# A change to a kernel

A Trainium2 kernel in raw Bass. Each change is traced through the code before it is run; then its result is given, and at the end why.

## The inputs

From the reference program:

~~~python
D_MODEL = 1024
BATCH = 1
SEQ = 512
DEPTH = 1
MEM_LEN = 256
HG_HEADS = 4
HG_DK = 128
HG_DV = 128
HG_WIDTH = HG_HEADS * HG_DV
HG_CHUNK = 64
SG_GROUPS = 4
SG_DIM = 128
SG_WIDTH = SG_GROUPS * SG_DIM
SG_CHUNK = 128
MIX_WIDTH = HG_WIDTH + SG_WIDTH
IN_WIDTH = 4 * HG_WIDTH + 2 * SG_WIDTH
X_HEADS = 4
X_HEAD_DIM = D_MODEL // X_HEADS
D_FF = 2816
ALPHA = (2.0 * DEPTH) ** 0.25
BETA = (8.0 * DEPTH) ** -0.25
LN_EPS = 1e-5
HEAD_DIM = 64
N_Q_HEADS = 8
N_KV_HEADS = 2
Q_PER_KV = N_Q_HEADS // N_KV_HEADS
ATTN_WIDTH = N_Q_HEADS * HEAD_DIM
KV_WIDTH = N_KV_HEADS * HEAD_DIM
ROPE_PAIRS = HEAD_DIM // 4
ROPE_THETA = 10000.0
Q_BLOCK = 128
POOL_WINDOWS = (2, 4, 8, 16)
N_POOL_GROUPS = len(POOL_WINDOWS)
POOL_WIDTH = D_MODEL - ATTN_WIDTH
POOL_GROUP_DIM = POOL_WIDTH // N_POOL_GROUPS
MIX_WIDTH_2 = ATTN_WIDTH + POOL_WIDTH
IN_WIDTH_2 = ATTN_WIDTH + 2 * KV_WIDTH + POOL_WIDTH
D_FF_2 = ((8 * D_MODEL // 3 + 255) // 256) * 256
GRID_W = 64
EPS = 1e-6
def setup_inputs(seed=0):
    out = dict(first_inputs(seed))
    for name, value in second_inputs(seed + 1).items():
        if name != "x":
            out[name + "_2"] = value
    return out
def setup_inputs(seed=0):
    import zlib
    import numpy as np
    out = dict(_drawn_inputs(seed))
    spreads = {}
    factors = {'ln1_b': 4.378,
     'hg_norm_g': 4.742,
     'sg_ln_g': 6.535,
     'sg_ln_b': 8.0,
     'sg_b_s': 4.916,
     'ln2_b': 5.184,
     'mem_ln_g': 8.0,
     'mem_ln_b': 8.0,
     'ln3_b': 5.337,
     'ln4_b': 5.355,
     'q_norm_g_2': 8.0,
     'k_norm_g_2': 8.0,
     'pool_b_2': 5.959,
     'pool_scale_2': 2.829,
     'norm2_g_2': 3.077}
    for name, (base, spread) in spreads.items():
        noise = np.random.default_rng([zlib.crc32(name.encode()), seed]).standard_normal(out[name].shape)
        drawn = base * np.exp(spread * noise) if base else spread * noise
        out[name] = __import__('jax').numpy.asarray(drawn.astype(out[name].dtype))
    for name, factor in factors.items():
        out[name] = (out[name] * factor).astype(out[name].dtype)
    return out
~~~

## The kernel

This version passes the check below. Parts that the changes do not touch are left out, as marked.

~~~python
from contextlib import ExitStack
import numpy as np
import concourse.bass as bass
from concourse import mybir
F32 = mybir.dt.float32
F32R = mybir.dt.float32r
I32 = mybir.dt.int32
ACT = mybir.ActivationFunctionType
ALU = mybir.AluOpType
AX = mybir.AxisListType
P = 128
T = 512
D = 1024
KD = D // P
# ... lines 15 to 29 left out
RAW = 6
# ... lines 31 to 33 left out
COLS = (slice(0, HALF), slice(HALF, T))
# ... lines 35 to 78 left out
def build(nc, A, out):
    ctx = ExitStack()
    with ctx:
        def sem(name):
            return ctx.enter_context(nc.semaphore(name))
# ... lines 84 to 91 left out
        bank = [ctx.enter_context(nc.psum_tensor(f"bank{i}", [P, T], F32)) for i in range(8)]
        res = sb("res", [P, KD, T])
        ahi = sb("ahi", [P, KD, T], F32R)
        squares = sb("squares", [P, KD, T], at=top[0])
        alo = sb("alo", [P, KD, T], F32R)
        wraw = sb("wraw", [P, RAW, KD * P])
        wlo = sb("wlo", [P, RAW, KD * P], F32R, at=top[0] - RAW * KD * P * 4)
        whi = sb("whi", [P, 4, KD * P], F32R)
# ... lines 100 to 132 left out
        hhi, hlo = hid[:, :, 0, :], hid[:, :, 1, :]
# ... lines 134 to 207 left out
        phases, blocks = {}, []
# ... lines 209 to 239 left out
        hi_ready = sem("hi_ready")
        lo_pool = sem("lo_by_pool")
        lo_dve = sem("lo_by_dve")
        block_done = sem("block_done")
# ... lines 244 to 248 left out
        act_dve = sem("operand_tile_by_dve")
# ... lines 250 to 254 left out
        class Signal:
            def __init__(self, s, base):
                self.sem, self.base = s, base
            def at(self, n):
                return self.sem, self.base + n
        class NormSignals:
            def __init__(self, s, norms=0, operands=0):
# ... lines 262 to 272 left out
                self.hi = Signal(s["operand_hi"], 16 * operands)
# ... lines 274 to 281 left out
        HALVED = {"ln1": NormSignals(half_sems), "ln3": NormSignals(half_sems, 1, 1), "ln4": NormSignals(half_sems, 2),
# ... lines 283 to 299 left out
        POOL, DVE = 0, 1
        DVE_SPLITS = ("out", "mk", "mv", "xq", "xo", "in2", "out2")
        def lo_owner(b):
            if 0 <= b - phases["in2"].base < 4:
                return POOL
            return DVE if b == 1 or b - phases["in"].base in (4, 5) or (b % 2 and blocks[b][0].name in DVE_SPLITS) else POOL
        LO = {}
        for b in range(len(blocks)):
            own = (lo_pool, lo_dve)[lo_owner(b)]
            LO[b] = own, 1 + sum(x[0] is own for x in LO.values())
        def plain(ph, j):
            return ph.base + j
        def freed(ph, j):
            return plain(ph, j) + 1
        def load_block(eng, ph, j):
            b = ph.base + j
            if b >= RAW:
                eng.wait_ge(block_done, b - RAW + 1)
            src = ph.src(j // 2, j % 2) if ph.kind == "up" else ph.src(j)
            dst = wraw[:, b % RAW, 0:ph.K * P].rearrange("p (k f) -> p k f", f=P)
            eng.dma_start(dst, src).then_inc(raw_ready[b % RAW], 16)
        def wait_raw(eng, b):
            eng.wait_ge(raw_ready[b % RAW], 16 * (b // RAW + 1))
        def wait_hi_slot(eng, b):
            if b >= 4:
                eng.wait_ge(block_done, b - 4 + 1)
        def split_hi(eng, b):
            n = blocks[b][0].K * P
            wait_raw(eng, b)
            wait_hi_slot(eng, b)
            eng.copy(whi[:, b % 4, 0:n], wraw[:, b % RAW, 0:n]).then_inc(hi_ready, 1)
        def split_lo(eng, b):
            n = blocks[b][0].K * P
            eng.wait_ge(hi_ready, b + 1)
            eng.tensor_tensor(wlo[:, b % RAW, 0:n], wraw[:, b % RAW, 0:n], whi[:, b % 4, 0:n],
                              ALU.subtract).then_inc(LO[b][0], 1)
        def act_weights(eng, b):
            if b >= len(blocks):
                return
            split_hi(eng, b)
        def pool_weights(eng, b):
            if b >= len(blocks):
                return
            if lo_owner(b) == POOL:
                split_lo(eng, b)
        def dve_weights(eng, b):
            if b >= len(blocks):
                return
            if lo_owner(b) == DVE:
                split_lo(eng, b)
        def bank_number(ph, j):
            return plain(ph, j) % BANKS
        def wait_bank(eng, ph, j):
            q, b = plain(ph, j), ph.base + j
            if q >= BANKS:
                eng.wait_ge(bank_free, q - BANKS + 1)
        def multiply(eng, ph, j, xhi, xlo, width=T):
            b = ph.base + j
            o = bank_of(ph, j)[:, 0:width]
            eng.wait_ge(hi_ready, b + 1)
            wait_bank(eng, ph, j)
            for k in range(ph.K):
                w = whi[:, b % 4, k * P:(k + 1) * P]
                eng.matmul(o, w, xhi[:, k, :], start=(k == 0), stop=False)
                eng.matmul(o, w, xlo[:, k, :], start=False, stop=False)
            eng.wait_ge(*LO[b])
            for k in range(ph.K):
# ... lines 367 to 384 stand in the diff
                for j in range(2):
                    b = ph.base + j
                    o = bank_of(ph, j)[:, 0:width]
                    eng.matmul(o, whi[:, b % 4, k * P:(k + 1) * P], xhi[:, k, :], start=(n == 0), stop=False)
                    eng.matmul(o, wlo[:, b % RAW, k * P:(k + 1) * P], xhi[:, k, :], start=False, stop=False)
                eng.wait_ge(*ready(n))
                for j in range(2):
                    b = ph.base + j
                    o = bank_of(ph, j)[:, 0:width]
                    mm = eng.matmul(o, whi[:, b % 4, k * P:(k + 1) * P], xlo[:, k, :], start=False, stop=(n == ph.K - 1))
                    if n == ph.K - 1:
                        mm.then_inc(block_done, 1)
        def multiply_hidden(eng, ph, t0):
            eng.wait_ge(hi_ready, ph.base + 2)
            for j in range(2):
                wait_bank(eng, ph, j)
                eng.wait_ge(*LO[ph.base + j])
            for k in range(ph.K):
                eng.wait_ge(hidden_hi, t0 + k + 1)
                for j in range(2):
                    b, o = ph.base + j, bank_of(ph, j)[:, :]
                    eng.matmul(o, whi[:, b % 4, k * P:(k + 1) * P], hhi[:, k, :], start=(k == 0), stop=False)
                    eng.matmul(o, wlo[:, b % RAW, k * P:(k + 1) * P], hhi[:, k, :], start=False, stop=False)
                eng.wait_ge(hidden_ready, t0 + k + 1)
                for j in range(2):
                    b, o = ph.base + j, bank_of(ph, j)[:, :]
                    mm = eng.matmul(o, whi[:, b % 4, k * P:(k + 1) * P], hlo[:, k, :], start=False, stop=(k == ph.K - 1))
                    if k == ph.K - 1:
                        mm.then_inc(block_done, 1)
        def bank_of(ph, j):
            return bank[bank_number(ph, j)]
        def wait_block(eng, ph, j):
            eng.wait_ge(block_done, plain(ph, j) + 1)
        NORMS = {"ln1": (True, V_LN1G, V_LN1B), "ln2": (True, V_LN2G, V_LN2B),
                 "ln3": (True, V_LN3G, V_LN3B), "ln4": (True, V_LN4G, V_LN4B),
                 "rms1": (False, V_N1, None), "rms2": (False, V_N2, None)}
        MAKERS = {"f1": [DVE] * KD, "out": [DVE, POOL] * (KD // 2), "xq": [DVE] * KD, "xo": [DVE] * KD, "out2": [DVE] * KD}
        MEAN_BANK = {"ln2": 6}
        SQ_BANK = {"ln2": 7}
        HALF_MEAN = {norm: (4, 6) for norm in ("ln1", "ln3", "ln4")}
        HALF_SQ = {"ln1": (5, 7), "ln3": (5, 7), "ln4": (5, 7), "rms1": (bank_number(phases["in2"], 2), 4), "rms2": (5, 7)}
# ... lines 426 to 444 left out
        def operand(layer, k):
            n = [0, 0]
            for name, makers in MAKERS.items():
                for i, m in enumerate(makers):
                    n[m] += 1
                    if name == layer and i == k:
                        return (act_pool, act_dve)[m], n[m]
# ... lines 452 to 454 left out
        SUM_STEPS = KD - 2
        s_ident = sem("identity_loaded")
        s_x = [sem(f"x_loaded{i}") for i in range(4)]
        s_mem, s_const, s_vec, s_ws, s_rows = (sem(n) for n in
                                                    ("mem_loaded", "consts_loaded", "vectors_loaded",
                                                     "spatial_loaded", "rows_loaded"))
# ... lines 461 to 466 stand in the diff
        s_wsT = sem("spatial_transposed")
        s_wTz = sem("spatial_zeroed")
        s_wTr = sem("spatial_ready")
        s_out = sem("out_stored")
        s_oT = sem("out_transposed")
        s_ob = sem("out_copied")
# ... lines 473 to 575 left out
        for g, (at, b) in enumerate(((11, 6), (15, 6), (19, 6), (21, 4))):
            if g == SG - 1:
                plan[at] += [("gelu", n) for n in range(3, 8)]
            plan[at] += [("turn", g)]
# ... lines 580 to 620 left out
        def last_block_in(ph, b):
            return max(j for j in range(ph.n) if bank_number(ph, j) == b)
        block = ctx.enter_context(nc.Block())
        @block.sync
        def _(sp):
            def vec_rows(row, ap, n):
# ... lines 627 to 637 stand in the diff
            for row, name in ((V_LN1G, "ln1_g"), (V_LN1B, "ln1_b"), (V_LN2G, "ln2_g"), (V_LN2B, "ln2_b"),
                              (V_MEMG, "mem_ln_g"), (V_MEMB, "mem_ln_b"), (V_LN3G, "ln3_g"), (V_LN3B, "ln3_b"),
                              (V_LN4G, "ln4_g"), (V_LN4B, "ln4_b"), (V_N1, "norm1_g_2"), (V_N2, "norm2_g_2")):
                vec_rows(row, A[name].rearrange("o (k p) -> (o k) p", p=P), KD)
            vec_rows(V_POOLB, A["pool_b_2"][0], 4)
            vec_rows(V_POOLS, A["pool_scale_2"].rearrange("o (k p) -> (o k) p", p=P), 4)
            vec_rows(V_HGN, A["hg_norm_g"], 1)
            vec_rows(V_LB, A["hg_lb_logits"].rearrange("l h d -> (l h) d"), 8)
            for row, name in ((V_QN, "q_norm_g_2"), (V_KN, "k_norm_g_2")):
                for half in range(2):
                    sp.dma_start(vrow[row:row + 1, half * HD:(half + 1) * HD], A[name]).then_inc(s_vec, 16)
            sp.dma_start(cmask[:, 0, :], A["c_masks"][len(LEVELS) + 1]).then_inc(s_const, 16)
            sp.dma_start(wsin[:, :, :], A["sg_w_s"][0].rearrange("g t s -> t g s")).then_inc(s_ws, 16)
            def stream(name):
                ph = phases[name]
                for j in range(4 if ph.base == 0 else 0, ph.n):
                    load_block(sp, ph, j)
            def ffn(name):
                for part in range(len(PARTS)):
                    stream(f"{name}_up{part}")
                    stream(f"{name}_down{part}")
            ffn("f1")
            for j in range(RAW):
                load_block(sp, phases["in"], j)
            wait_block(sp, phases["f1_down2"], KD - 1)
            sp.dma_start(masks[:, :, :], A["c_masks"][0:len(LEVELS) + 1].rearrange("n p f -> p n f")).then_inc(s_masks, 16)
            sp.dma_start(restart[:, :], A["c_restart"].broadcast_to([P, T])).then_inc(s_masks, 16)
            for n, ap in enumerate((A["sg_ln_g"].rearrange("o g c -> o (g c)"), A["sg_ln_b"].rearrange("o g c -> o (g c)"),
                                    A["sg_b_s"].rearrange("o g c -> o (g c)"))):
                sp.dma_start(sgb[:, n, :], ap.broadcast_to([P, T])).then_inc(s_rows, 16)
            for j in range(RAW, 24):
                load_block(sp, phases["in"], j)
            for j in range(4):
                load_block(sp, phases["out"], j)
            sp.wait_ge(*operand("out", KD - 1))
            sp.dma_start(memin[:, :, :], A["mem"][0].rearrange("(n p) d -> p n d", p=P)).then_inc(s_mem, 16)
            for j in range(4, KD):
                load_block(sp, phases["out"], j)
            for name in ("mk", "mv", "xq", "xo"):
                stream(name)
            def tables():
                wait_block(sp, phases["xo"], KD - 1)
                sp.dma_start(rope[:, :, :], A["c_rope"].rearrange("n p t -> p n t")).then_inc(s_rope, 16)
                sp.dma_start(poolw[:, :, :], A["pool_w_2"][0].rearrange("g c d -> c g d")).then_inc(s_rope, 16)
                for n in range(2):
                    load_counts(n)
            def load_counts(n):
                if n >= 2:
                    sp.wait_ge(s_pool, n - 1)
                sp.dma_start(rcnt[:, n % 2, :],
                             A["c_rcnt"][POOL_ORDER[n]:POOL_ORDER[n] + 1, :].broadcast_to([P, T])).then_inc(s_rcn[n % 2], 16)
            ffn("f2")
            tables()
            stream("in2")
            for j in range(4):
                load_block(sp, phases["out2"], j)
            for n in range(2, 4):
                load_counts(n)
            for j in range(4, KD):
                load_block(sp, phases["out2"], j)
            ffn("f3")
            for j in range(KD):
                sp.wait_ge(s_ob, j + 1)
                sp.dma_start(out[0].rearrange("(n p) d -> p n d", p=P)[:, :, j * P:(j + 1) * P],
                             ob[:, j % 2, :, :]).then_inc(s_out, 16)
                sp.wait_ge(s_out, 16 * (j + 1))
        @block.scalar
        def _(act):
            link = linker(act, act_chain)
            def hi_stream(ph, j):
                act_weights(act, ph.base + j + AHEAD)
            def silu_gate(ph, j, t0):
# ... lines 710 to 713 left out
                act.activation(gate[:, tile % 2, :], bank_of(ph, j)[:, :], ACT.Silu).then_inc(gate_done, 1)
            def square_res(j, ph):
# ... lines 716 to 718 left out
                act.activation(square[:, j % 2, :], res[:, j, :], ACT.Square).then_inc(square_done, 1)
            def square_tile(ph, norm, j, h=None):
                s, at = HALVED[norm], slice(0, T) if h is None else COLS[h]
# ... lines 722 to 727 left out
                act.activation(square[:, j % 2, at], res[:, j, at], ACT.Square).then_inc(s.squares.sem, 1)
# ... lines 729 to 741 left out
            def affine(norm, h, k):
# ... lines 743 to 745 left out
                if norm != "ln4":
                    act.activation(ahi[:, k, at], res[:, k, at], ACT.Identity, bias=b, scale=g).then_inc(s.hi.sem, 1)
                act.activation(res[:, k, at], res[:, k, at], ACT.Identity, bias=b, scale=g).then_inc(s.normed.sem, 1)
            def square_normed(h, k):
                s = HALVED["rms1"]
                act.wait_ge(*HALVED["ln4"].normed.at(8 * h + k + 1))
                act.activation(squares[:, k, COLS[h]], res[:, k, COLS[h]], ACT.Square).then_inc(s.squares.sem, 1)
            def cast(norm, h, k):
                s, at = HALVED[norm], COLS[h]
                act.wait_ge(*s.scaled.at(8 * h + k + 1))
                act.copy(ahi[:, k, at], scaled_tile(k)[:, at]).then_inc(s.hi.sem, 1)
# ... lines 757 to 840 left out
            def second_norm(m):
# ... lines 842 to 847 left out
                if m - 1 in LN2_AT:
# ... lines 849 to 851 left out
                    act.activation(ahi[:, k, :], res[:, k, :], ACT.Identity, bias=b, scale=g).then_inc(hi_act, 1)
                    act.activation(res[:, k, :], res[:, k, :], ACT.Identity, bias=b, scale=g).then_inc(normed, 1)
            def ffn(name, last, once=None):
                for part in range(len(PARTS)):
                    ph = phases[f"{name}_up{part}"]
                    t0 = part_tile0(ph.name)
                    for j in range(ph.n):
                        if j % 2 == 0:
                            silu_gate(ph, j, t0)
                        if j or ph.base == 0 or part:
                            hi_stream(ph, j)
                    if once and part == 0:
                        once()
                    ph = phases[f"{name}_down{part}"]
                    if last and part == len(PARTS) - 1:
                        use_logs()
                        last(ph)
# ... lines 869 to 881 stand in the diff
                act.activation(small[:, S_E0:S_E0 + 8], small[:, S_E0:S_E0 + 8], ACT.Exp).then_inc(s_lbe, 1)
            ffn("f1", lambda ph: layer_norm_halves(ph, phases["in"], "ln1"), bound_exps)
            def mixer(kind, n):
                if kind == "forget":
                    wait_in(act, FZ0 + n)
                    link(act.activation(cum[:, n, :], mk[:, n, :], ACT.Sigmoid))
# ... lines 888 to 931 left out
            for n, k in enumerate(OUT_TILES):
# ... lines 933 to 935 left out
                act.copy(ahi[:, k, :], mixed(k)).then_inc(hi_act, 1)
            use_logs()
            for j in range(KD):
# ... lines 939 to 944 left out
                if j == MEM_AT + 1:
                    for k in range(KD):
                        act.wait_ge(s_ma, k + 1)
                        act.copy(mhi[:, k, :], mval[:, k % MVAL, :]).then_inc(s_mh, 1)
# ... lines 949 to 960 left out
            def attended_hi(h):
                for d in range(2):
                    act.wait_ge(s_pv, 2 * h + d + 1)
                    act.copy(ahi[:, 2 * h + d, :], bank[ATTEND_BANK[h] + d][:, :]).then_inc(s_ah, 1)
            def take_turned(h):
# ... lines 966 to 968 left out
                act.copy(pxT[:, h % 2, 1, :], bank[5][:, :]).then_inc(s_pca, 1)
# ... lines 970 to 997 left out
            def prepare(kind, j):
# ... lines 999 to 1005 left out
                elif kind == "stack":
                    act.wait_ge(s_hr, j + 1)
                    for n in range(2):
                        own = slice(HD * n, HD * n + HD)
                        act.copy(sst[own, 2 * (j - 1) + n, :], in2_dst(j)[own, :]).then_inc(s_sth, 1)
                elif kind == "take_k":
                    for g in range(2):
                        act.wait_ge(s_dup, g + 1)
                        act.copy(khi[:, g, :], bank[DUP_BANK[g]][:, :]).then_inc(s_kh, 1)
# ... lines 1015 to 1022 left out
            def take_transposed(h, st):
# ... lines 1024 to 1026 left out
                act.copy(psT[:, h % 2, st, :], bank[3 + st % 2][:, :]).then_inc(s_pca, 1)
            def attended_hi(h):
                if h % 2:
                    act.wait_ge(s_pv, 2 * XH + h + 1)
                    act.copy(ahi[:, h // 2, :], bank[6 + (h // 2) % 2][:, :]).then_inc(s_ah, 1)
            for h in range(QH):
# ... lines 1033 to 1036 left out
                if 0 <= h - POOL_AT - 1 < 4:
                    n = h - POOL_AT - 1
                    act.wait_ge(s_py, n + 1)
                    act.copy(ahi[:, 4 + POOL_ORDER[n], :], po[:, n % 2, :]).then_inc(s_pyh, 1)
# ... lines 1041 to 1049 left out
        def _(pool):
# ... lines 1051 to 1053 left out
            def low(norm, h, k):
                s, at = HALVED[norm], COLS[h]
                if HALF_MAKERS[k] == POOL:
                    pool.wait_ge(*(s.normed if norm in ("ln1", "ln3") else s.hi).at(8 * h + k + 1))
                    src = res[:, k, at] if norm in ("ln1", "ln3") else scaled_tile(k)[:, at]
                    pool.tensor_tensor(alo[:, k, at], src, ahi[:, k, at], ALU.subtract).then_inc(s.lo_pool.sem, 1)
# ... lines 1060 to 1073 left out
            def ffn(name, last):
                for part in range(len(PARTS)):
                    ph = phases[f"{name}_up{part}"]
                    for j in range(ph.n):
                        if j or ph.base == 0 or part:
                            lo_stream(ph, j)
                    ph = phases[f"{name}_down{part}"]
                    if last and part == len(PARTS) - 1:
                        last(ph)
                        return
                    for j in range(KD):
                        lo_stream(ph, j)
# ... lines 1086 to 1091 left out
            def level_args(s):
# ... lines 1093 to 1101 left out
                pool.tensor_tensor(o[:, :, 1, :], b[:, :, 1, :], ref, ALU.subtract).then_inc(s_arg, 1)
# ... lines 1103 to 1116 left out
            for n, k in enumerate(OUT_TILES):
                if by("out", n) == POOL:
                    pool.wait_ge(hi_act, n + 1)
                    pool.tensor_tensor(alo[:, k, :], mixed(k), ahi[:, k, :], ALU.subtract).then_inc(act_pool, 1)
            for j in range(KD):
                lo_stream(phases["out"], j)
                if j == MEM_AT + 1:
                    for k in range(KD):
                        pool.wait_ge(s_mh, k + 1)
                        pool.tensor_tensor(mlo[:, k, :], mval[:, k % MVAL, :], mhi[:, k, :], ALU.subtract).then_inc(s_ml, 1)
# ... lines 1127 to 1133 left out
            for n, g in enumerate(POOL_ORDER):
# ... lines 1135 to 1149 left out
                pool.tensor_tensor(su[:, n, 8:8 + T], src[:, 8:8 + T], su[:, n, 8:8 + T], ALU.subtract).then_inc(s_pool, 1)
# ... lines 1151 to 1153 left out
        def _(dve):
# ... lines 1155 to 1157 left out
            def split_hidden(tile, at):
                dve.wait_ge(value_done, tile + 1)
                dve.tensor_copy(hhi[:, at, :], hval[:, tile % 2, :]).then_inc(hidden_hi, 1)
                dve.wait_ge(hidden_hi, tile + 1)
                dve.tensor_tensor(hlo[:, at, :], hval[:, tile % 2, :], hhi[:, at, :], ALU.subtract).then_inc(hidden_ready, 1)
            def hidden(ph, j, t0, scale):
# ... lines 1164 to 1168 left out
                dve.scalar_tensor_tensor(out=hval[:, tile % 2, :], in0=gate[:, tile % 2, :], scalar=scale,
                                         in1=bank_of(ph, j)[:, :], op0=ALU.mult, op1=ALU.mult).then_inc(value_done, 1)
# ... lines 1171 to 1173 left out
            def add_res(ph, j, scale):
                wait_block(dve, ph, j)
                dve.scalar_tensor_tensor(out=res[:, j, :], in0=res[:, j, :], scalar=scale,
                                         in1=bank_of(ph, j)[:, :], op0=ALU.mult, op1=ALU.add).then_inc(bank_free, 1)
            def add_sums(j):
# ... lines 1179 to 1183 left out
                last = (res[:, 0, :], square[:, 0, :]) if j == 1 else (sum1[:, :], sum2[:, :])
                dve.tensor_tensor(sum1[:, :], last[0], res[:, j, :], ALU.add)
                dve.tensor_tensor(sum2[:, :], last[1], square[:, j % 2, :], ALU.add).then_inc(sums_done, 1)
            def second_norm(m):
                def lo(k):
                    dve.wait_ge(normed, k + 1)
                    dve.tensor_tensor(alo[:, k, :], res[:, k, :], ahi[:, k, :], ALU.subtract).then_inc(act_dve, 1)
# ... lines 1191 to 1195 left out
                if m in LN2_AT:
# ... lines 1197 to 1199 left out
                    dve.tensor_tensor(res[:, k, :], res[:, k, :], square_mean_of("ln2"), ALU.mult).then_inc(scaled, 1)
# ... lines 1201 to 1216 left out
            def sum_tile(norm, j, h=None):
# ... lines 1218 to 1221 left out
                last = (res[:, 0, at], square[:, 0, at]) if j == 1 else (sum1[:, at], sum2[:, at])
                if NORMS[norm][0]:
                    dve.tensor_tensor(sum1[:, at], last[0], res[:, j, at], ALU.add)
                dve.tensor_tensor(sum2[:, at], last[1], square[:, j % 2, at], ALU.add).then_inc(s.sums.sem, 1)
# ... lines 1226 to 1234 left out
            def scale_tile(norm, h, k):
                s, at = HALVED[norm], COLS[h]
                dve.wait_ge(*s.rstd.at(h + 1))
                dve.tensor_tensor(res[:, k, at], res[:, k, at], square_half_mean(norm, h), ALU.mult).then_inc(s.scaled.sem, 1)
# ... lines 1239 to 1250 left out
            def low(norm, h, k):
                s, at = HALVED[norm], COLS[h]
                if HALF_MAKERS[k] == DVE:
                    dve.wait_ge(*(s.normed if norm in ("ln1", "ln3") else s.hi).at(8 * h + k + 1))
                    src = res[:, k, at] if norm in ("ln1", "ln3") else scaled_tile(k)[:, at]
                    dve.tensor_tensor(alo[:, k, at], src, ahi[:, k, at], ALU.subtract).then_inc(s.lo_dve.sem, 1)
# ... lines 1257 to 1271 left out
            def layer_norm_halves(ph, nx, norm, alpha):
# ... lines 1273 to 1287 left out
                low(norm, 0, 2)
# ... lines 1289 to 1293 left out
                low(norm, 0, 4)
                low(norm, 0, 6)
# ... lines 1296 to 1301 left out
                for k in range(2, KD):
                    standardise(norm, 1, k)
                    low(norm, 1, k - 2)
                low(norm, 1, 6)
            def scale_norm_halves(ph, nx, norm, alpha):
# ... lines 1307 to 1309 left out
                low(norm, 0, 0)
# ... lines 1311 to 1315 left out
                low(norm, 0, 2)
# ... lines 1317 to 1321 left out
                low(norm, 0, 4)
# ... lines 1323 to 1325 left out
                low(norm, 0, 6)
                lo_stream(nx, 0)
                for k in range(KD):
                    rescale(norm, 1, k)
                    if k:
                        low(norm, 1, k - 1)
                low(norm, 1, KD - 1)
            def two_norms_halves(ph, nx, alpha):
# ... lines 1334 to 1355 left out
                for k in range(KD):
                    rescale("rms1", 0, k)
                    if k >= 1:
                        low("rms1", 0, k - 1)
                for k in range(2, KD):
                    standardise("ln4", 1, k)
                for k in range(KD):
                    rescale("rms1", 1, k)
                    if k >= 1:
                        low("rms1", 1, k - 1)
            def ffn(name, alpha, scale, last, once=None):
                for part in range(len(PARTS)):
                    ph = phases[f"{name}_up{part}"]
                    t0 = part_tile0(ph.name)
                    for j in range(ph.n):
                        if j % 2:
                            hidden(ph, j, t0, scale)
                        if j or ph.base == 0 or part:
                            lo_stream(ph, j)
                    if once and part == 0:
                        once()
                    ph = phases[f"{name}_down{part}"]
                    if last and part == len(PARTS) - 1:
                        last(ph)
                        return
                    for j in range(KD):
                        add_res(ph, j, alpha if part == 0 else 1.0)
                        lo_stream(ph, j)
                        if part == len(PARTS) - 1 and j >= 1:
                            store_tile(j - 1)
                store_tile(KD - 1)
            def store_tile(j):
                dve.wait_ge(s_oT, j + 1)
# ... lines 1389 to 1398 stand in the diff
                link(dve.tensor_scalar(vcol(V_QN), vcol(V_QN), HD ** -0.5, None, ALU.mult))
                link(dve.tensor_tensor(small[:, S_LB:S_LB + 4], vecs[:, V_LB:V_LB + 4], vecs[:, V_LB + 4:V_LB + 8], ALU.max))
                dve.tensor_tensor(small[:, S_E0:S_E0 + 4], vecs[:, V_LB:V_LB + 4], small[:, S_LB:S_LB + 4], ALU.subtract).then_inc(s_vecs, 1)
                dve.tensor_tensor(small[:, S_E1:S_E1 + 4], vecs[:, V_LB + 4:V_LB + 8], small[:, S_LB:S_LB + 4], ALU.subtract).then_inc(s_vecs, 1)
                dve.wait_ge(s_wsT, 1)
                dve.wait_ge(s_wTz, 1)
# ... lines 1405 to 1412 left out
            ffn("f1", ALPHA, 0.5, lambda ph: layer_norm_halves(ph, phases["in"], "ln1", 1.0), vectors)
# ... lines 1414 to 1442 left out
            def mixer(kind, n):
# ... lines 1444 to 1462 left out
                elif kind == "ends":
# ... lines 1464 to 1467 left out
                    dve.tensor_tensor(kend[:, :].rearrange("p (n t) -> p n t", t=P), ct[:, 0:3, P - 1:P].broadcast_to([P, 3, P]),
                                      ct[:, 0:3, :], ALU.subtract).then_inc(s_kd, 1)
# ... lines 1470 to 1523 left out
            for n, tasks in enumerate(plan):
# ... lines 1525 to 1534 left out
                dve.tensor_copy(IN_DST[n], bank_of(phases["in"], n)[:, :]).then_inc(bank_free, 1)
                if n:
                    lo_stream(phases["in"], n)
            for n, k in enumerate(OUT_TILES):
                if n == 5:
                    mixer("gate", 3)
                if by("out", n) == DVE:
                    dve.wait_ge(hi_act, n + 1)
                    dve.tensor_tensor(alo[:, k, :], mixed(k), ahi[:, k, :], ALU.subtract).then_inc(act_dve, 1)
# ... lines 1544 to 1546 left out
            for j in range(KD):
# ... lines 1548 to 1558 left out
                if j == MEM_AT:
                    dve.wait_ge(s_mr, 1)
                    for t in range(MT):
                        dve.tensor_scalar(memin[:, t, :], memin[:, t, :], mmv[:, t, 0:1], mrs[:, t:t + 1],
                                          ALU.subtract, ALU.mult).then_inc(s_mn, 1)
# ... lines 1564 to 1570 left out
            for j in range(KD):
                wait_block(dve, phases["mk"], j)
                dve.tensor_copy(kx[:, j, :], bank_of(phases["mk"], j)[:, 0:MEM]).then_inc(bank_free, 1)
                lo_stream(phases["mk"], j)
                second_norm(j)
            for j in range(KD):
# ... lines 1577 to 1579 left out
                dve.tensor_copy(vxt[:, j % 2, :], bank_of(phases["mv"], j)[:, 0:MEM]).then_inc(bank_free, 1)
# ... lines 1581 to 1594 left out
            def attended_lo(h):
                for d in range(2):
                    dve.wait_ge(s_ah, 2 * h + d + 1)
                    dve.tensor_tensor(alo[:, 2 * h + d, :], bank[ATTEND_BANK[h] + d][:, :], ahi[:, 2 * h + d, :], ALU.subtract).then_inc(act_dve, 1)
# ... lines 1599 to 1611 left out
            for j in range(KD):
                wait_block(dve, phases["xq"], j)
                dve.tensor_scalar(qx[:, j, :], bank_of(phases["xq"], j)[:, :], (D // XH) ** -0.5, None, ALU.mult).then_inc(bank_free, 1)
# ... lines 1615 to 1650 left out
            def prepare(kind, j):
# ... lines 1652 to 1673 left out
                elif kind == "take_k":
                    for g in range(2):
                        dve.wait_ge(s_kh, g + 1)
                        dve.tensor_tensor(klo[:, g, :], bank[DUP_BANK[g]][:, :], khi[:, g, :], ALU.subtract).then_inc(s_dupc, 1)
                elif kind == "stack":
                    for n in range(2):
                        own, other = slice(HD * n, HD * n + HD), slice(HD * (1 - n), HD * (1 - n) + HD)
                        dve.wait_ge(s_sth, 2 * (j - 1) + n + 1)
                        dve.tensor_tensor(sst[other, 2 * (j - 1) + n, :], x[own, :], sst[own, 2 * (j - 1) + n, :],
                                          ALU.subtract).then_inc(s_stl, 1)
            for j, tasks in enumerate(plan2):
# ... lines 1685 to 1690 left out
                dve.tensor_copy(in2_dst(j), bank_of(phases["in2"], j)[:, :]).then_inc(bank_free, 1)
# ... lines 1692 to 1698 left out
            def attended_lo(h):
                if h % 2:
                    dve.wait_ge(s_ah, 2 * XH + h // 2 + 1)
                    dve.tensor_tensor(alo[:, h // 2, :], bank[6 + (h // 2) % 2][:, :], ahi[:, h // 2, :],
                                      ALU.subtract).then_inc(act_dve, 1)
            for h in range(QH):
# ... lines 1705 to 1709 left out
                if 0 <= h - POOL_AT - 2 < 4:
# ... lines 1711 to 1713 left out
                    dve.tensor_tensor(alo[:, 4 + g, :], po[:, n % 2, :], ahi[:, 4 + g, :], ALU.subtract).then_inc(act_dve, 1)
                if 0 <= h - POOL_AT - 1 < 4:
# ... lines 1716 to 1718 left out
                    if n >= 2:
                        dve.wait_ge(*operand("out2", OUT2_TILES.index(4 + POOL_ORDER[n - 2])))
# ... lines 1721 to 1732 left out
        def _(pe):
# ... lines 1734 to 1741 left out
            def made(layer):
                return lambda k: operand(layer, k)
            def stats(norm, ph):
                last = KD - 1
# ... lines 1746 to 1748 left out
                pe.wait_ge(bank_free, freed(ph, last))
                pe.matmul(mean_of(norm), mats[:, C_MEAN, :], res[:, last, :], start=False, stop=True).then_inc(stat_mean, 1)
                pe.wait_ge(square_done, KD)
                pe.matmul(square_mean_of(norm), mats[:, C_MEAN, :], square[:, last % 2, :], start=False, stop=True).then_inc(stat_sq, 1)
            def half_stats(ph, norm, h):
                s, at, last = HALVED[norm], COLS[h], KD - 1
                pe.wait_ge(*s.sums.at(sum_number(last - 1, h)))
                if NORMS[norm][0]:
# ... lines 1757 to 1759 left out
                    else:
                        pe.wait_ge(bank_free, freed(ph, last))
                    pe.matmul(mean_half(norm, h), mats[:, C_MEAN, :], res[:, last, at], start=False, stop=True).then_inc(s.mean.sem, 1)
                pe.matmul(square_half_mean(norm, h), mats[:, C_MEAN, :], sum2[:, at], start=True, stop=False)
                pe.wait_ge(*s.squares.at(square_number(last, h)))
                pe.matmul(square_half_mean(norm, h), mats[:, C_MEAN, :], square[:, last % 2, at], start=False, stop=True).then_inc(s.sq.sem, 1)
            def multiply_half(ph, j, h, xhi, xlo):
                b, at = ph.base + j, COLS[h]
                o = bank_of(ph, j)[:, at]
                pe.wait_ge(hi_ready, b + 1)
                for k in range(ph.K):
                    w = whi[:, b % 4, k * P:(k + 1) * P]
                    pe.matmul(o, w, xhi[:, k, at], start=(k == 0), stop=False)
                    pe.matmul(o, w, xlo[:, k, at], start=False, stop=False)
                pe.wait_ge(*LO[b])
                for k in range(ph.K):
                    mm = pe.matmul(o, wlo[:, b % RAW, k * P:(k + 1) * P], xhi[:, k, at],
                                   start=False, stop=(k == ph.K - 1))
                return mm
            def tail(ph, norm, xhi, xlo):
                s = HALVED[norm]
                for j in range(4, KD):
                    wait_bank(pe, ph, j)
                    multiply_half(ph, j, 0, xhi, xlo).then_inc(s.first.sem, 1)
                for j in range(4, KD):
                    pe.wait_ge(*s.added.at(j - 3))
                    multiply_half(ph, j, 1, xhi, xlo).then_inc(block_done, 1)
                    if j == 4:
                        half_stats(ph, norm, 0)
            def pair_half(nx, norm, h, between=None):
                s, at = HALVED[norm], COLS[h]
                pe.wait_ge(hi_ready, nx.base + 2)
                for j in range(2):
                    if h == 0:
                        wait_bank(pe, nx, j)
                    pe.wait_ge(*LO[nx.base + j])
                for k in range(KD):
                    if between:
                        between(k)
                    pe.wait_ge(*s.hi.at(8 * h + k + 1))
                    for j in range(2):
                        b, o = nx.base + j, bank_of(nx, j)[:, at]
                        pe.matmul(o, whi[:, b % 4, k * P:(k + 1) * P], ahi[:, k, at], start=(k == 0), stop=False)
                        pe.matmul(o, wlo[:, b % RAW, k * P:(k + 1) * P], ahi[:, k, at], start=False, stop=False)
                    pe.wait_ge(*low_half(norm, h, k))
                    for j in range(2):
                        b, o = nx.base + j, bank_of(nx, j)[:, at]
                        mm = pe.matmul(o, whi[:, b % 4, k * P:(k + 1) * P], alo[:, k, at], start=False, stop=(k == KD - 1))
                        if h and k == KD - 1:
                            mm.then_inc(block_done, 1)
            STATS_AT = 3
            def head(nx, norm, between, middle=None):
                pair_half(nx, norm, 0, between)
                wait_bank(pe, nx, 2)
                multiply_half(nx, 2, 0, ahi, alo)
# ... lines 1815 to 1817 left out
                multiply_half(nx, 3, 0, ahi, alo)
                pair_half(nx, norm, 1)
                for j in range(2, 4):
                    multiply_half(nx, j, 1, ahi, alo).then_inc(block_done, 1)
            def one_norm(ph, nx, norm, xhi, xlo):
                tail(ph, norm, xhi, xlo)
                head(nx, norm, lambda k: half_stats(ph, norm, 1) if k == STATS_AT else None)
# ... lines 1825 to 1830 left out
            def two_norms(ph, nx):
                tail(ph, "ln4", hhi, hlo)
                for k in range(KD):
                    if k == STATS_AT:
                        half_stats(ph, "ln4", 1)
                    if k == 0:
                        pe.wait_ge(bank_free, freed(ph, KD - 2))
                    add_square(0, k)
                def squares():
# ... lines 1840 to 1850 stand in the diff
                        once()
                    ph = phases[f"{name}_down{part}"]
                    t0 = part_tile0(ph.name)
                    multiply_hidden(pe, ph, t0)
                    if last and part == len(PARTS) - 1:
                        for j in range(2, 4):
                            multiply(pe, ph, j, hhi, hlo)
                        last(ph)
                        return
                    for j in range(1, KD):
                        if j >= 2:
                            multiply(pe, ph, j, hhi, hlo)
                        if part == len(PARTS) - 1 and j >= 1:
                            store_tile(ph, j - 1)
                store_tile(ph, KD - 1)
            def store_tile(ph, j):
# ... lines 1867 to 1869 left out
                for t in range(TT):
                    i = pe.transpose(bank[4 + j % 2][:, t * P:(t + 1) * P], res[:, j, t * P:(t + 1) * P], ident)
                i.then_inc(s_oT, 1)
            def four(o, src, s):
                for t in range(TT):
                    i = pe.transpose(o[:, t * P:(t + 1) * P], src[:, t * P:(t + 1) * P], ident)
                i.then_inc(s, 1)
# ... lines 1877 to 1883 stand in the diff
            def turn_vectors():
                pe.wait_ge(s_const, 32)
                pe.wait_ge(s_vec, 16 * 20)
                pe.transpose(bank[4][:, 0:V_ROWS], vrow[0:V_ROWS, :], ident[0:V_ROWS, 0:V_ROWS]).then_inc(s_vT0, 1)
                pe.wait_ge(s_ws, 16)
# ... lines 1889 to 1898 stand in the diff
                    e = NTH[s]
                    pe.wait_ge(s_qk, e + 1)
                    q, k, w = qt[:, e % 2, :], kt[:, e % 2, :], P // 2
                else:
                    q, k, w = mq[:, h, :], mk[:, h, :], P
                if s >= 2:
                    pe.wait_ge(s_put, s - 1)
# ... lines 1906 to 1910 left out
            def mixer(kind, n):
# ... lines 1912 to 1950 left out
                elif kind == "turn":
# ... lines 1952 to 1964 left out
            for n, tasks in enumerate(plan):
                if n >= 4:
                    multiply(pe, ph, n, ahi, alo)
# ... lines 1968 to 1978 left out
            linear("out", after=turn_memory, order=OUT_TILES)
# ... lines 1980 to 2018 left out
            def cross_attend(h):
# ... lines 2020 to 2023 left out
                elif h >= 2:
                    pe.wait_ge(*operand("xo", 2 * (h - 2) + 1))
# ... lines 2026 to 2103 left out
            def self_attend(h, st):
# ... lines 2105 to 2107 left out
                if st == 0:
                    pe.wait_ge(s_pcd, XH + h + 1)
                    pe.wait_ge(s_pca, XH + 3 * (h + 1))
                    if h >= 4 and h % 2 == 0:
                        pe.wait_ge(*operand("out2", OUT2_TILES.index(h // 2 - 2)))
# ... lines 2113 to 2153 left out
~~~

## The check

Each version is built for the chip and then run in the instruction-level simulator with its race detector on. The run must end, and the outputs must be finite and agree with the reference within bounds. A version can fail by a data race, a semaphore race, a deadlock, NaN or inf, wrong values, a read of memory that it has not written, or a refusal by the build. The simulator fills memory that was never written with NaN and refuses most reads of bytes that still belong to an earlier tile.

## Change 1, to the kernel above

~~~diff
--- before.py
+++ after.py
@@ -367,18 +367,14 @@
                 mm = eng.matmul(o, wlo[:, b % RAW, k * P:(k + 1) * P], xhi[:, k, :],
                                 start=False, stop=(k == ph.K - 1))
             mm.then_inc(block_done, 1)
-        def multiply_two(eng, ph, xhi, xlo, width, ready, before=None, order=None):
+        def multiply_two(eng, ph, xhi, xlo, width, ready, order=None):
             eng.wait_ge(hi_ready, ph.base + 2)
             for j in range(2):
                 wait_bank(eng, ph, j)
                 eng.wait_ge(*LO[ph.base + j])
             for n, k in enumerate(order or range(ph.K)):
-                if before:
-                    before(n)
                 hi = HI_OF.get(ph.name.split("_")[0])
-                if ph.base == 0:
-                    eng.wait_ge(s_xhi, n + 1)
-                elif hi is None:
+                if hi is None:
                     eng.wait_ge(*ready(n))
                 else:
                     eng.wait_ge(hi_act, hi + n + 1)
@@ -461,6 +457,7 @@
         s_masks = sem("masks_loaded")
         s_xT = sem("x_transposed")
         s_xhi = sem("x_hi")
+        s_xres = sem("x_residual")
         s_vT0 = sem("vectors_transposed")
         s_vecs = sem("vectors_ready")
         s_lbe = sem("bound_exps")
@@ -627,11 +624,12 @@
                 sp.dma_start(vrow[row:row + n, :], ap).then_inc(s_vec, 16)
             sp.dma_start(mats[:, C_ID, :], A["c_mats"][C_ID]).then_inc(s_ident, 16)
             xv = A["x"][0].rearrange("(n p) d -> p n d", p=P)
-            for j in range(2):
-                load_block(sp, phases["f1_up0"], j)
             for part in range(4):
                 at = slice(part * D // 4, (part + 1) * D // 4)
                 sp.dma_start(xin[:, :, at], xv[:, :, at]).then_inc(s_x[part], 16)
+                if part == 0:
+                    for j in range(2):
+                        load_block(sp, phases["f1_up0"], j)
             for j in range(2, 4):
                 load_block(sp, phases["f1_up0"], j)
             sp.dma_start(mats[:, 1:C_N, :], A["c_mats"][1:C_N].rearrange("n p f -> p n f")).then_inc(s_const, 16)
@@ -869,13 +867,18 @@
                         return
                     for j in range(KD):
                         hi_stream(ph, j)
-            for b in range(2):
-                split_hi(act, b)
-            for k in range(KD):
-                act.wait_ge(s_xT, k + 1)
-                act.copy(ahi[:, k, :], bank[4 + k % 4][:, :])
-                act.copy(res[:, k, :], bank[4 + k % 4][:, :]).then_inc(s_xhi, 1)
-                if k == 4:
+            def x_part(p):
+                for k in range(2 * p, 2 * p + 2):
+                    act.wait_ge(s_xT, k + 1)
+                    act.copy(ahi[:, k, :], bank[4 + k % 4][:, :]).then_inc(s_xhi, 1)
+                if p == 0:
+                    for b in range(2):
+                        split_hi(act, b)
+                for k in range(2 * p, 2 * p + 2):
+                    act.copy(res[:, k, :], bank[4 + k % 4][:, :]).then_inc(s_xres, 1)
+            for p in range(KD // 2):
+                x_part(p)
+                if p == 2:
                     split_hi(act, 2)
             def bound_exps():
                 act.wait_ge(s_vecs, 2)
@@ -1389,10 +1392,11 @@
                 if j >= 2:
                     dve.wait_ge(s_out, 16 * (j - 1))
                 dve.tensor_copy(ob[:, j % 2, :, :], bank[4 + j % 2][:, :].rearrange("p (n f) -> p n f", f=P)).then_inc(s_ob, 1)
-            split_lo(dve, 1)
             for k in range(KD):
                 dve.wait_ge(s_xhi, k + 1)
-                dve.tensor_tensor(alo[:, k, :], res[:, k, :], ahi[:, k, :], ALU.subtract).then_inc(act_dve, 1)
+                dve.tensor_tensor(alo[:, k, :], bank[4 + k % 4][:, :], ahi[:, k, :], ALU.subtract).then_inc(act_dve, 1)
+                if k == 1:
+                    split_lo(dve, 1)
             def vectors():
                 dve.wait_ge(s_vT0, 1)
                 link(dve.tensor_copy(vecs[:, 0:V_ROWS], bank[4][:, 0:V_ROWS]))
@@ -1840,11 +1844,11 @@
                     for k in range(KD):
                         add_square(1, k)
                 head(nx, "rms1", None, squares)
-            def ffn(name, last, once=None, before=None):
+            def ffn(name, last, once=None):
                 for part in range(len(PARTS)):
                     ph = phases[f"{name}_up{part}"]
                     if ph.base == 0:
-                        multiply_two(pe, ph, ahi, alo, T, made(name), before)
+                        first_blocks(ph)
                     for j in range(0 if part else 2 if ph.base == 0 else 4, ph.n):
                         multiply(pe, ph, j, ahi, alo)
                     if once and part == 0:
@@ -1877,7 +1881,8 @@
             def turn_x(k):
                 pe.wait_ge(s_x[k // 2], 16)
                 if k >= 4:
-                    pe.wait_ge(s_xhi, k - 3)
+                    pe.wait_ge(s_xres, k - 3)
+                    pe.wait_ge(*operand("f1", k - 4))
                 for t in range(TT):
                     i = pe.transpose(bank[4 + k % 4][:, t * P:(t + 1) * P], xin[:, t, k * P:(k + 1) * P], ident)
                 i.then_inc(s_xT, 1)
@@ -1889,10 +1894,36 @@
                 for g in range(SG):
                     i = pe.transpose(bank[5][:, g * P:(g + 1) * P], wsin[:, g, :], ident)
                 i.then_inc(s_wsT, 1)
+            def first_blocks(ph):
+                def turn(p):
+                    for k in range(2 * p, 2 * p + 2):
+                        turn_x(k)
+                def high(p, b):
+                    pe.wait_ge(hi_ready, b + 1)
+                    o = bank_of(ph, b)[:, :]
+                    for k in range(2 * p, 2 * p + 2):
+                        w = whi[:, b, k * P:(k + 1) * P]
+                        pe.wait_ge(s_xhi, k + 1)
+                        pe.matmul(o, w, ahi[:, k, :], start=(k == 0), stop=False)
+                        pe.wait_ge(*operand("f1", k))
+                        pe.matmul(o, w, alo[:, k, :], start=False, stop=False)
+                def low(p, b):
+                    pe.wait_ge(*LO[b])
+                    o = bank_of(ph, b)[:, :]
+                    for k in range(2 * p, 2 * p + 2):
+                        mm = pe.matmul(o, wlo[:, b, k * P:(k + 1) * P], ahi[:, k, :], start=False, stop=(k == KD - 1))
+                    if p == KD // 2 - 1:
+                        mm.then_inc(block_done, 1)
+                turn(0)
+                for p in range(KD // 2):
+                    for b in range(2):
+                        high(p, b)
+                    if p + 1 < KD // 2:
+                        turn(p + 1)
+                    for b in range(2):
+                        low(p, b)
             pe.wait_ge(s_ident, 16)
-            for k in range(2):
-                turn_x(k)
-            ffn("f1", lambda ph: one_norm(ph, phases["in"], "ln1", hhi, hlo), turn_vectors, lambda k: turn_x(k + 2) if k < KD - 2 else None)
+            ffn("f1", lambda ph: one_norm(ph, phases["in"], "ln1", hhi, hlo), turn_vectors)
             def level_product(s):
                 h, n = STEPS[s]
                 if n < len(LEVELS):
~~~

### Trace

1. The diff, hunk by hunk.
- Hunk 1: `multiply_two` loses `before` and the `ph.base == 0` wait on `s_xhi`.
- Hunk 2: new semaphore `s_xres`.
- Hunk 3: SP issues x part 0 (`s_x[0]`), weight blocks 0 and 1 (`raw_ready[0..1]`), then x parts 1 to 3.
- Hunk 4: ACT's `x_part(p)`. The `ahi` copy from `bank[4 + k % 4]` now increments `s_xhi`; the `res` copy from the same bank comes later and increments `s_xres`; `split_hi` 0 and 1 sit between them at p = 0, and `split_hi(act, 2)` follows p = 2.
- Hunk 5: DVE's `alo` subtract reads `bank[4 + k % 4]` in place of `res`; `split_lo(dve, 1)` moves behind k = 1.
- Hunk 6: PE's `ffn` calls `first_blocks(ph)` for block base 0.
- Hunk 7: `turn_x(k)`, k >= 4, waits on `s_xres >= k - 3` and `operand("f1", k - 4)`.
- Hunk 8: `first_blocks` with `turn`, `high`, `low`; the two early `turn_x` calls go.

2. Hunk 3. Each `s_x[part]` and each of the `raw_ready` slots 0 to 3 still receives one DMA of 16 at this point, and blocks 0 to 3 are below `RAW`, so `load_block` has no wait. The reordering changes no count.

3. Operand legality in hunk 5. `tensor_tensor(alo, bank[...], ahi, subtract)` has one PSUM input and one SBUF input. The Trainium skill, "PSUM — Partial Sum Buffer", allows VectorE to read PSUM with at most one tensor input from there. The operand is legal. The bank bytes are written by `turn_x(k)` (four transposes, 512 columns), ordered by `s_xT` to ACT, then `s_xhi` to DVE. `ahi[:, k, :]` is written by the copy that increments `s_xhi`. Both inputs are written before the read.

4. Readers of banks 4 to 7, by hand. Tile k sits in bank 4 + k % 4: k = 0 to 7 gives 4, 5, 6, 7, 4, 5, 6, 7.
ACT at p = 0: `s_xT >= 1`, copy `ahi[0]` from bank 4 (`s_xhi` = 1); `s_xT >= 2`, copy `ahi[1]` from bank 5 (`s_xhi` = 2); `split_hi` 0, 1; copy `res[0]` from bank 4 (`s_xres` = 1); copy `res[1]` from bank 5 (`s_xres` = 2).
ACT at p = 1: `ahi[2]` from bank 6 (`s_xhi` = 3), `ahi[3]` from bank 7 (`s_xhi` = 4), `res[2]` from bank 6, `res[3]` from bank 7, with no instruction between `ahi[3]` and `res[2]`.
ACT at p = 3: `ahi[6]` bank 6, `ahi[7]` bank 7 (`s_xhi` = 8), `res[6]` bank 6, `res[7]` bank 7.
DVE at tile k: `dve.wait_ge(s_xhi, k + 1)`, then the read of bank 4 + k % 4 over all 128 partitions and 512 columns.

5. Is DVE's read of a bank ordered against ACT's `res` copy from that bank? DVE's only wait is `s_xhi`, which the first of ACT's two reads raises. DVE has no wait on `s_xres` in this loop. ACT's `res` copy `act.copy(res[:, k, :], bank[4 + k % 4][:, :]).then_inc(s_xres, 1)` has no wait of its own, and none on `act_dve`. Indirect paths remain to be tested.
- p = 0: the waits ahead of `res[0]` are `raw_ready` for blocks 0 and 1 (`wait_hi_slot` is empty for b < 4), which come from DMA alone. No DVE event lies upstream of them.
- In the other direction, DVE k = 0 needs only `s_xhi >= 1`. DVE k = 1 needs `s_xhi >= 2`. `split_lo(dve, 1)` waits on `hi_ready >= 2` after both, which orders nothing about `res[0]` or `res[1]`, since these come after `split_hi`.
- p = 1: `s_xT >= 4` comes after PE's `high(0, ·)`, which waited on `operand("f1", 0)` and `operand("f1", 1)`. That covers DVE tiles 0 and 1 only, and arrives after ACT's `res[0]`, `res[1]` were already issued. For tile 3, `s_xhi` = 4 releases DVE onto bank 7 while ACT runs `res[2]` and next `res[3]` from bank 7.
- p = 3: `s_xhi` = 8 releases DVE onto bank 7, and `res[7]` reads bank 7 with no edge either way.
So for all eight tiles a ScalarE read and a VectorE read of one bank, on all four quadrants, have no order. The Trainium skill, "PSUM — Partial Sum Buffer", states that two engines on one bank × quadrant collide, a ScalarE read with a VectorE read included, and that colliding readers mostly get wrong data. Before the change DVE read `res` in SBUF and ACT was the only reader of these banks. This is a bank conflict, first met at k = 0 on bank 4.

6. Bank reuse by `turn_x`. At k = 4 (bank 4): `s_xres >= 1` covers ACT's `res[0]`, and `operand("f1", 0)` is `act_dve >= 1`, as `MAKERS["f1"]` is all DVE. ACT's `ahi[0]` read is upstream of DVE's subtract. At k = 7: `s_xres >= 4`, `act_dve >= 4`, tile 3 on bank 7. The overwrite is closed by hunk 7.

7. A cycle? PE runs `turn(0)`, `high(0, 0)`, `high(0, 1)`, `turn(1)`, `low(0, ·)`, `high(1, ·)`, `turn(2)`, and so on. `high(0, b)` needs `hi_ready >= b + 1`, given by ACT after `s_xT >= 2`, and `act_dve` 1 and 2, given by DVE after `s_xhi` 1 and 2. `low(0, 1)` needs `LO[1]`, from `split_lo(dve, 1)` after `hi_ready >= 2`. `turn(2)` needs `s_xres` 1, 2 and `act_dve` 1, 2, all given. `turn(3)` needs `s_xres` 3, 4, given in p = 1. `split_hi(act, 2)` needs only `raw_ready[2]`. `LO[0]` belongs to POOL, whose opening lines are left out. No cycle appears in the printed lines.

8. Accumulation in `first_blocks`. Each block b has its own `bank_of(ph, b)`, with `start` at k = 0 in `high` and `stop` at k = 7 in `low`. Per k the three products hi·hi, hi·lo, lo·hi are all present. `block_done` rises twice at p = 3, b = 0 first, as before. `BANKS` is left out, so the dropped `wait_bank` is empty only if `BANKS` >= 2; blocks 0 and 1 map to banks 0 and 1 on that condition. The interleaved transposes go to banks 4 to 7 and clear no bit of those groups.

9. Waits lost with the move. `res` readiness used to ride on `s_xhi`. `add_res` first reads `res` after `block_done` of a down block, which follows `hi_ready` increments that ACT issues after all `res` copies. `turn_vectors` writes banks 4 and 5, whose last reads on ACT are `res[4]`, `res[5]`; `s_xhi` 7 and `hi_ready >= 3` come later on ACT's queue and PE waits on both. ACT's queue is FIFO; whether a later increment proves an earlier completion, the Trainium skill does not say, so these stay lesser possibilities. Hunk 1 removes a branch that no printed caller reaches now.

10. Weighing. The build has nothing to refuse, and no deadlock shows. The missing edge of step 5 is structural and present on every schedule, from the first tile on, ahead of anything in step 9. The expected result is a failure by data race: a PSUM bank conflict between ACT's `res` copy and DVE's `alo` subtract, first on bank 4. A pass would need the detector to overlook read-against-read conflicts in PSUM.

Verdict before the run: it fails with a data race (chance of passing: 10 in 100).

### Result

The version failed with a data race.

~~~text
PsumBankConflict: PSUM bank conflict (core 0): Activation READ(bank4) and the earlier DVE READ(bank4) both use PSUM bank 4, partitions 0-31, and nothing orders them: the earlier instruction is DVE instruction #1 and engine Activation is only synchronized with DVE instructions through #0.
Prior Instruction I-3535 : DVE TensorTensor wait:S[x_hi]>=1 out=[dt.float32r@alo_52_set:[[4096, 128], [1, 512]]] in=[dt.float32@bank4_set:[[512, 128], [1, 512]], dt.float32r@ahi_50_set:[[4096, 128], [1, 512]]] op=AluOpType.subtract  update:S[operand_tile_by_dve]++1
Current Instruction I-774 : ACT TensorCopy out=[dt.float32@res_49_set:[[4096, 128], [1, 512]]] in=[dt.float32@bank4_set:[[512, 128], [1, 512]]]  update:S[x_residual]++1
~~~

## Trying a fix

Step 5 found this. The message pairs ACT's `res` copy (I-774) with DVE instruction #1, the `x_hi >= 1` subtract (I-3535), on bank 4; ACT is synchronized only through #0. The `res` copy needs the DVE completion already counted by `operand("f1", k)`, which keeps both direct bank reads.

~~~diff
--- before.py
+++ after.py
@@ -876,4 +876,5 @@
                         split_hi(act, b)
                 for k in range(2 * p, 2 * p + 2):
+                    act.wait_ge(*operand("f1", k))
                     act.copy(res[:, k, :], bank[4 + k % 4][:, :]).then_inc(s_xres, 1)
             for p in range(KD // 2):
~~~

For every tile the order in its bank becomes `ahi` copy, DVE subtract, `res` copy, then reuse by `turn_x`. `operand("f1", k)` means `act_dve >= k + 1`. The new wait closes no cycle: both `s_xhi` increments of a pair and `split_hi` 0 and 1, needed by `split_lo(dve, 1)`, precede it. The main risk is a hidden reuse of banks 4 to 7 or of `xin` in left-out lines, now reached under different waits. Chance of passing: 87 in 100.

The patched version passed the check.

The run confirms, in the simulator and not on a chip, that the direct wait cures the bank conflict while hunks 4, 5 and 8 stay. ACT's later copies now also wait behind DVE's subtracts, an overlap given up. The forecast's "For every tile" goes too far for "then reuse by `turn_x`": that call reuses the banks of tiles 0 to 3 only. By the printed lines there is another place to mend: DVE's wait could name `s_xres` in place of `s_xhi`, which would put its read behind ACT's last read of the tile. That was not run, and no hunk was tested alone.

## Why change 1 failed

The rule is in the Trainium skill, "PSUM — Partial Sum Buffer": two engines on one bank × quadrant must be kept apart, read against read included. In the passing kernel ACT made both reads, `s_xhi` rode on the second, and DVE read `res` in SBUF. On a chip, by that page, overlapping reads raise `PSUM_COLLISION` and mostly return wrong data; whether they overlap at k = 0 depends on timing (not run).

The trace in hindsight. Step 5 decided it. Two statements there are false. It gives `raw_ready`, from DMA alone, as the waits ahead of `res[0]`; ACT's waits on `s_xT` 1 and 2, raised by PE's transposes, stand there too, though no DVE event lies upstream of them either. The other is that `s_xT >= 4` "arrives after ACT's `res[0]`, `res[1]` were already issued". No line orders that increment behind those copies; it is ACT's wait on it that stands after them in program order. Its sentence that ACT was the only reader of these banks before the change is true of the x tiles only: DVE's `vectors` and `store_tile` also read bank 4, and `store_tile` bank 5. The conclusion holds. Steps 7 and 8 rested on left-out lines (POOL's opening, `BANKS`). The patched version keeps `first_blocks` without `wait_bank` and ends, which settles both doubts in the simulator only. Step 9's doubts concern ACT's `res` copies, which the patched version still has on ACT's queue; its pass shows that the check accepts the waits on later increments of that queue as they stand.

To carry over. When a change moves a read from SBUF to a PSUM bank, or moves a semaphore increment from an engine's last read of a bank to an earlier one, list every engine's reads and writes of that bank and check that semaphores, directly or through other engines, order each cross-engine pair that shares a 32-partition quadrant, reads against reads too.
